# A change to a kernel

A Trainium2 kernel in raw Bass. Each change is traced through the code before it is run; then its result is given, and at the end why.

## The inputs

From the reference program:

~~~python
D_MODEL = 1024
BATCH = 1
SEQ = 512
DEPTH = 1
NSA_HEADS = 16
NSA_KV_GROUPS = 2
NSA_HEADS_PER_GROUP = NSA_HEADS // NSA_KV_GROUPS
NSA_HEAD_DIM = 64
CMP_BLOCK = 32
CMP_STRIDE = 16
CMP_HIDDEN = 256
SLC_BLOCK = 64
SLC_TOPN = 16
WINDOW = 512
Q_BLOCK = 128
ROPE_THETA = 500000.0
ROPE_DIM = NSA_HEAD_DIM // 4
FORCED_SCORE = 1.0e4
RET_HEADS = 8
RET_KEY_DIM = 64
RET_VAL_DIM = 128
RET_CHUNK = 128
RET_ROPE_THETA = 10000.0
D_FF = 2816
EPS = 1e-6
GN_EPS = 1e-5
NEG_INF = -1e30
NSA_Q_W = NSA_HEADS * NSA_HEAD_DIM
NSA_KV_W = NSA_KV_GROUPS * NSA_HEAD_DIM
NSA_GATE_W = 3 * NSA_HEADS
RET_QK_W = RET_HEADS * RET_KEY_DIM
RET_V_W = RET_HEADS * RET_VAL_DIM
IN_WIDTHS = (NSA_Q_W, NSA_KV_W, NSA_KV_W, NSA_KV_W, NSA_KV_W, NSA_KV_W, NSA_KV_W,
             NSA_GATE_W, RET_QK_W, RET_QK_W, RET_V_W, RET_V_W, 2 * D_MODEL)
D_IN = sum(IN_WIDTHS)
CHUNK = 64
SB_HEADS = 8
SB_HEAD_DIM = 64
SB_WIDTH = SB_HEADS * SB_HEAD_DIM
DA_HEADS = 4
DA_HEAD_DIM = 64
N_SUB = 3
NEG = -1e30
def setup_inputs(seed=0):
    out = dict(first_inputs(seed))
    for name, value in second_inputs(seed + 1).items():
        if name != "x":
            out[name + "_2"] = value
    return out
def setup_inputs(seed=0):
    import zlib
    import numpy as np
    out = dict(_drawn_inputs(seed))
    spreads = {}
    factors = {'ffn1_norm': 5.087,
     'mix_norm': 3.817,
     'cmp_pos_emb': 15.469,
     'ret_gn_gain': 22.806,
     'ffn2_norm': 19.424,
     'final_norm': 7.937,
     'b_ada_2': 3.785,
     'da_lambda_q1_2': 64.0,
     'da_lambda_k1_2': 64.0,
     'da_subln_2': 19.064,
     'norm_pre_2': 4.032,
     'norm_post_2': 4.082,
     'da_lambda_q2_2': 8.0,
     'da_lambda_k2_2': 7.623}
    for name, (base, spread) in spreads.items():
        noise = np.random.default_rng([zlib.crc32(name.encode()), seed]).standard_normal(out[name].shape)
        drawn = base * np.exp(spread * noise) if base else spread * noise
        out[name] = __import__('jax').numpy.asarray(drawn.astype(out[name].dtype))
    for name, factor in factors.items():
        out[name] = (out[name] * factor).astype(out[name].dtype)
    return out
~~~

## The kernel

This version passes the check below. Parts that the changes do not touch are left out, as marked.

~~~python
import math
from contextlib import ExitStack
import numpy as np
import concourse.bass as bass
from concourse import mybir
F32 = mybir.dt.float32
F32R = mybir.dt.float32r
BF16 = mybir.dt.bfloat16
ALU = mybir.AluOpType
ACT = mybir.ActivationFunctionType
AX = mybir.AxisListType
P = 128
T = 512
TB = T // P
D = 1024
KD = D // P
# ... lines 17 to 20 left out
DH = 64
SCALE = DH ** -0.5
N_CMP = (T - 32) // 16 + 1
# ... lines 24 to 70 left out
    def sem(self, name):
        if name not in self.sems:
            self.sems[name] = self.stack.enter_context(self.nc.semaphore(name))
        return self.sems[name]
    def to(self, name, *event, by=1):
        self.count[name] = self.count.get(name, 0) + by
        assert (name, event) not in self.made, (name, event)
        self.made[name, event] = self.count[name]
        return by
    def at(self, name, *event):
        if self.known is None:
            return 1
        return self.known[name, event]
class Kernel:
    def __init__(self, nc, dram, out, known, stack):
        self.nc, self.dram, self.out, self.stack = nc, dram, out, stack
        self.plan, self.n_units, _ = stream_plan()
        self.signals = Signals(nc, stack, known)
        self.sem, self.to, self.at = self.signals.sem, self.signals.to, self.signals.at
# ... lines 90 to 111 left out
        (self.sq, self.ssq, self.tmp), region = place(
            squares, ("sq", [P, 2, T], F32), ("ssq", [P, T], F32), ("tmp", [P, 4, T], F32))
        (self.y1,), _ = place(start + KD * T * 4, ("y_over_hs", [P, KD, T], F32))
        (self.a_s,), behind = place(region, ("ffn_act", [P, 2, KF, T], F32R))
        (self.masks,), _ = place(behind, ("masks", [P, 2, P], F32))
        (ada_w,), _ = place(behind, ("ada_w", [P, 2, ADA_CHUNK], F32))
        self.ada_w, self.ada_acc = (ada_w[:, 0, :], ada_w[:, 1, :], self.sq[:, 1, :]), (self.rs_in, self.ssq)
        self.ps = self.stack.enter_context(nc.psum_tensor("ps", [P, 8, T], F32))
# ... lines 120 to 122 left out
        self.rs, self.eps, self.col_in = self.sq[:, 0, :], self.tiny[:, 14:15], self.coef[:, 6, 0:4]
        (pqr, self.vg, self.gates, self.vr), _ = place(
            region, ("pqr", [P, 20, T], F32), ("vg", [P, TB, 5, DH + 1], F32), ("gates", [P, TB, 54], F32),
            ("vr", [P, TB, D], F32))
# ... lines 127 to 157 left out
        (cxs_k_hi,), _ = place(squares, ("cxs_k_hi", [P, wide], F32R))
        (cxs_k_lo,), _ = place(zone + 4 * T * 4 // 2, ("cxs_k_lo", [P, wide], F32R))
# ... lines 160 to 167 left out
        (self.scratch_n,), _ = place(region + 8 * T * 4, ("rope_scratch", [P, T], F32))
        (self.half_n,), _ = place(region + 11 * T * 4, ("half_of_out", [P, T], F32))
        self.scratch_cmp = self.tmp[:, 2, :]
        self.early_gate = {0: self.ps[:, 0, :], 1: self.ps[:, 4, :], 2: self.pq[:, 9, :], 3: self.pq[:, 10, :]}
        (mix_hi, self.ret_hi, mix_lo_1, self.ret_lo, self.att_hi, self.att_lo, mix_lo_2), _ = place(
            region, ("mix_hi_a", [P, KD, T], F32R), ("ret_hi", [P, KD, T], F32R), ("mix_lo_a", [P, 4, T], F32R),
            ("ret_lo", [P, KD, T], F32R), ("att_hi", [P, KD, T], F32R), ("att_lo", [P, KD, T], F32R),
            ("mix_lo_a_end", [P, 2, T], F32R))
        (mix_lo_3,), _ = place(squares + 5 * T * 4, ("mix_lo_a_tmp", [P, 2, T], F32R))
# ... lines 177 to 184 left out
        (self.sb_work, self.sp_hi, self.sp_lo, self.tri), _ = place(
            parts, ("sb_work", [P, 5 * T // 2], F32), ("sp_hi", [P, 5 * T // 2], F32R),
            ("sp_lo", [P, 5 * T // 2], F32R), ("tri", [P, 2, P], F32R))
# ... lines 188 to 191 left out
        (self.pt_d, self.gained, self.sq_d, self.rstd_d), _ = place(
            parts, ("turned_d", [P, 3 * self.PT_AT + T], F32), ("gained", [P, T], F32), ("sq_d", [P, T], F32),
            ("rstd_d", [P, T], F32))
        self.slopes = self.p2[:, 17, 0:8]
        (self.da_out,), _ = place(region + 8 * T * 4, ("da_out", [P, 2, 4, T], F32R))
        (self.sb_out,), _ = place(region, ("sb_out", [P, 2, 4, T], F32R))
        (gate_b,), _ = place(region + 18 * T * 4, ("gate_b", [P, 4, T], F32))
        (gate_b_end,), _ = place(parts + (3 * self.PT_AT + 4 * T) * 4, ("gate_b_end", [P, T], F32))
        self.gate_b = [gate_b[:, j, :] for j in range(4)] + [self.p2[:, 16, :], gate_b_end[:, :]]
        (mix_b,), _ = place(region + 28 * T * 4, ("mix_b", [P, 2, KD, T], F32R))
        self.mix_parts["b"] = tuple([mix_b[:, part, j, :] for j in range(KD)] for part in range(2))
        (self.y2,), _ = place(region, ("y_over_region", [P, KD, T], F32))
# ... lines 204 to 216 left out
    def act_split(self, g):
# ... lines 218 to 223 left out
        nc.scalar.activation(self.split[:, s, 0, :], self.raw[:, s, :], ACT.Copy).then_inc(self.sem("unit_hi"), 1)
# ... lines 225 to 241 left out
    LATE = ("a.ffn1", "a.in", "a.ffn2")
    POOL_TILES = (1, 3, 5)
# ... lines 244 to 255 stand in the diff
    def pe_mean_square_again(self, n):
# ... lines 257 to 264 stand in the diff
        nc.tensor.matmul(self.ps[:, bank, :], self.ones[:, :], diag, start=True, stop=True).then_inc(
            sem("rstd_rows"), to("rstd_rows", n))
    def dve_diagonal(self, n, column, diag):
        wide = lambda a: a.rearrange("p (a n) -> p a n", a=TB)
# ... lines 269 to 277 stand in the diff
    def act_rs(self, n, out):
        self.nc.scalar.wait_ge(self.sem("rstd_rows"), self.at("rstd_rows", n))
        self.nc.scalar.activation(out, self.ps[:, 7, :], ACT.Copy).then_inc(self.sem("rs"), self.to("rs", n))
    def dve_rstd(self, n, column=None):
        nc, sem, to, at = self.nc, self.sem, self.to, self.at
        column = self.tiny[:, 4:8] if column is None else column
        nc.vector.wait_ge(sem("root"), at("root", n))
        nc.vector.reciprocal(column, self.tiny[:, 0:4]).then_inc(sem("rstd"), to("rstd", n))
        nc.vector.wait_ge(sem("rstd"), at("rstd", n))
        self.dve_diagonal(n, column, self.rs)
    def x_ready(self, e, n, j):
        done = "x_by_pool" if j in self.POOL_TILES else "x_by_dve"
        e.wait_ge(self.sem(done), self.at(done, n, j))
    def act_rstd_again(self, n):
        nc, sem, to, at = self.nc, self.sem, self.to, self.at
        for j in range(KD):
            self.x_ready(nc.scalar, n, j)
            if j >= 4:
                nc.scalar.wait_ge(sem("x_summed"), at("x_summed", n, j - 4))
# ... lines 297 to 303 stand in the diff
            sem("tile_hi"), to("tile_hi", n, j))
    def dve_late_lo(self, n, gain, j):
        nc, sem, to, at = self.nc, self.sem, self.to, self.at
        nc.vector.wait_ge(sem("tile_hi"), at("tile_hi", n, j))
        nc.vector.scalar_tensor_tensor(self.hs[:, 1, j, :], self.x[:, j, :], gain[:, j:j + 1],
                                       self.hs[:, 0, j, :].bitcast(F32), ALU.mult, ALU.subtract).then_inc(
# ... lines 310 to 320 stand in the diff
        nc.scalar.wait_ge(sem("two_roots"), at("two_roots", "inverse", n))
        nc.scalar.activation(self.small[:, 0:4], self.tiny[:, 4:8], ACT.Sqrt).then_inc(sem("root"), to("root", n))
        nc.scalar.wait_ge(sem("two_roots"), at("two_roots", "square", n))
        self.act_root(after, self.tiny[:, 8:12], self.small[:, 4:8])
    def dve_two_roots(self, n, after):
        nc, sem, to, at = self.nc, self.sem, self.to, self.at
        mean, inverse, both = (self.tiny[:, k:k + 4] for k in (0, 4, 8))
        first, root, second, product = (self.small[:, k:k + 4] for k in (0, 4, 8, 12))
        nc.vector.wait_ge(sem("mean_square"), at("mean_square", n))
        nc.vector.tensor_scalar(mean, self.ps[:, 4:8, 0], 1.0 / D, EPS, ALU.mult, ALU.add).then_inc(
            sem("two_roots"), to("two_roots", "mean", n))
        nc.vector.wait_ge(sem("two_roots"), at("two_roots", "mean", n))
# ... lines 333 to 339 stand in the diff
        nc.vector.wait_ge(sem("rstd"), at("rstd", after))
        nc.vector.tensor_tensor(product, first, second, ALU.mult).then_inc(sem("two_roots"), to("two_roots", "product", n))
        nc.vector.wait_ge(sem("two_roots"), at("two_roots", "product", n))
        self.dve_diagonal(after, product, self.sq[:, 0, :])
        self.dve_diagonal(n, first, self.sq[:, 1, :])
        nc.vector.wait_ge(sem("rstd_rows"), at("rstd_rows", after))
    def dve_normed_x(self, n, gain):
        self.nc.vector.wait_ge(self.sem("rstd_rows"), self.at("rstd_rows", "a.final"))
# ... lines 348 to 350 left out
                                                                             self.to("x_normed", n, j))
    def dve_normed_to_hs(self, n, gain, rs, shift):
# ... lines 353 to 359 stand in the diff
        scale(0)
# ... lines 361 to 369 stand in the diff
        nc.vector.scalar_tensor_tensor(lo, src, shift[:, j:j + 1], hi.bitcast(F32), ALU.add, ALU.subtract).then_inc(
            sem("tile_lo"), to("tile_lo", n, j))
# ... lines 372 to 378 stand in the diff
    def act_hs(self, n, src_of, shift):
        nc, sem, to, at = self.nc, self.sem, self.to, self.at
        hi = self.h_parts[0]
# ... lines 382 to 388 stand in the diff
                i = nc.scalar.activation(hi[:, j, :], src, ACT.Copy)
            else:
                i = nc.scalar.activation(hi[:, j, :], src, ACT.Identity, bias=shift[:, j:j + 1])
            i.then_inc(sem("tile_hi"), to("tile_hi", n, j))
# ... lines 393 to 399 stand in the diff
        nc.tensor.wait_ge(sem("unit_lo"), g + 2)
        for j in range(KD):
            ready(j)
            hi, lo = parts(j)
            for u in range(2):
                mm = self.three_passes(self.ps[:, u, :], slice(j * P, (j + 1) * P), hi, lo, (g + u) % RING, j == 0,
# ... lines 406 to 410 left out
    def pe_ffn(self, pre, in_front=None, hook=None):
        nc, sem, to, at = self.nc, self.sem, self.to, self.at
        late = pre in self.LATE
# ... lines 414 to 417 left out
        for t, u, g in self.units(pre + ".up"):
# ... lines 419 to 422 left out
            elif in_front:
                nc.tensor.wait_ge(sem("resid"), at("resid", in_front, 4 + u))
# ... lines 425 to 431 left out
            if late and g == first + 1:
                self.pe_mean_square(pre)
            if late and g == first + 2:
                self.pe_rows(pre, 7, self.rs)
            if hook:
                hook(pre, t, u)
        for t, u, g in self.units(pre + ".down"):
            mt, part = u // 3, u % 3
            if part == 0 and t == 0:
                nc.tensor.wait_ge(sem(free[mt % 2]), at(free[mt % 2], pre, last, mt // 2))
# ... lines 442 to 447 stand in the diff
                    nc.tensor.wait_ge(sem("act_lo"), at("act_lo", pre, (k0 + j) // 2, (k0 + j) % 2))
                mm = self.three_passes(self.ps[:, mt, :], slice(j * P, (j + 1) * P), self.a_s[:, 0, k0 + j, :],
                                       self.a_s[:, 1, k0 + j, :], g % RING, k0 + j == 0, k0 + j == KF - 1)
            mm.then_inc(sem("unit_used"), 1)
    def act_ffn(self, pre, residual):
        nc, sem, to, at = self.nc, self.sem, self.to, self.at
        late = pre in self.LATE
# ... lines 455 to 457 left out
        for t, u, g in self.units(pre + ".up"):
# ... lines 459 to 461 left out
            if late and g == first:
# ... lines 463 to 465 left out
                self.act_rs(pre, self.rs)
# ... lines 467 to 470 left out
            if u % 2 == 0:
# ... lines 472 to 477 left out
                gate = self.tmp[:, f, :] if late else self.ps[:, u, :]
                nc.scalar.activation(self.tmp[:, f, :], gate, ACT.Silu).then_inc(sem("silu"), to("silu", pre, t, f))
            else:
                nc.scalar.wait_ge(sem("act_mul"), at("act_mul", pre, t, f))
                nc.scalar.activation(self.a_s[:, 0, 2 * t + f, :], self.tmp[:, 2 + f, :], ACT.Copy).then_inc(
# ... lines 483 to 490 left out
    def dve_ffn(self, pre, residual, hook=None):
        nc, sem, to, at = self.nc, self.sem, self.to, self.at
        late = pre in self.LATE
        if late:
            self.dve_rstd(pre)
            nc.vector.wait_ge(sem("rs"), at("rs", pre))
        for t, u, g in self.units(pre + ".up"):
            f = u // 2
            if u % 2 == 0:
                if late:
# ... lines 501 to 503 left out
                    nc.vector.tensor_tensor(self.tmp[:, f, :], self.ps[:, u, :], self.rs, ALU.mult).then_inc(
# ... lines 505 to 512 left out
            if late:
                up = self.tmp[:, 2 + f, :]
                nc.vector.tensor_tensor(up, self.ps[:, u, :], self.rs, ALU.mult).then_inc(
# ... lines 516 to 518 left out
            nc.vector.tensor_tensor(self.tmp[:, 2 + f, :], up, self.tmp[:, f, :], ALU.mult).then_inc(
# ... lines 520 to 537 left out
    NORM_AFTER = {"a.ffn1": "a.in", "a.out": "a.ffn2", "a.ffn2": "a.final", "b.ffn1": "b.post1", "b.out": "b.post2",
                  "b.ffn2": "b.end"}
    def dve_clear_ssq(self, stage):
        n = self.NORM_AFTER[stage]
        self.nc.vector.memset(self.ssq[:, :], 0.0).then_inc(self.sem("ssq"), self.to("ssq", n, -1))
        if n == "a.final":
            self.nc.vector.memset(self.tmp[:, 2, :], 0.0).then_inc(self.sem("ssq_gained"), self.to("ssq_gained", n, -1))
    def dve_into_ssq(self, n, j):
        nc, sem, to, at = self.nc, self.sem, self.to, self.at
# ... lines 547 to 550 left out
        nc.vector.tensor_tensor(self.ssq[:, :], self.ssq[:, :], self.sq[:, j % 2, :], ALU.add).then_inc(
            sem("ssq"), to("ssq", n, j))
    def act_square(self, n, j, src):
        nc, sem, to, at = self.nc, self.sem, self.to, self.at
        if j >= 2:
            nc.scalar.wait_ge(sem("ssq"), at("ssq", n, j - 2))
        nc.scalar.activation(self.sq[:, j % 2, :], src, ACT.Square).then_inc(sem("squared"), to("squared", n, j))
    def act_square_residual(self, gain=None):
        def residual(stage, j, bank, g):
            nc, sem, to, at = self.nc, self.sem, self.to, self.at
            n = self.NORM_AFTER[stage]
            nc.scalar.wait_ge(sem("resid"), at("resid", stage, j))
            self.act_square(n, j, self.x[:, j, :])
            if gain is not None:
                if j >= 2:
                    nc.scalar.wait_ge(sem("ssq_gained"), at("ssq_gained", n, j - 2))
                nc.scalar.activation(self.tmp[:, j % 2, :], self.x[:, j, :], ACT.Square,
                                     scale=gain[:, j:j + 1]).then_inc(sem("squared_gained"), to("squared_gained", n, j))
# ... lines 569 to 572 left out
    def act_late_residual(self, gain):
        def residual(stage, j, bank, g):
            n = self.NORM_AFTER[stage]
            self.nc.scalar.wait_ge(self.sem("resid"), self.at("resid", stage, j))
# ... lines 577 to 579 left out
    def dve_add_residual(self, scale, late=None, gained=False):
        def residual(stage, j, bank):
            nc, sem, to, at = self.nc, self.sem, self.to, self.at
            n = self.NORM_AFTER[stage]
            nc.vector.scalar_tensor_tensor(self.x[:, j, :], self.ps[:, bank, :], scale, self.x[:, j, :], ALU.mult,
                                           ALU.add).then_inc(sem("resid"), to("resid", stage, j))
# ... lines 586 to 588 left out
            if gained and j < KD - 1:
                nc.vector.wait_ge(sem("squared_gained"), at("squared_gained", n, j))
                nc.vector.wait_ge(sem("ssq_gained"), at("ssq_gained", n, j - 1))
                nc.vector.tensor_tensor(self.tmp[:, 2, :], self.tmp[:, 2, :], self.tmp[:, j % 2, :], ALU.add).then_inc(
                    sem("ssq_gained"), to("ssq_gained", n, j))
        return residual
    def dve_keep_output(self, y, coef):
        def residual(stage, j, bank):
            n = self.NORM_AFTER[stage]
            self.nc.vector.wait_ge(self.sem("squared"), self.at("squared", n, j))
            self.nc.vector.tensor_scalar(y[:, j, :], self.ps[:, bank, :], coef[:, j:j + 1], None, ALU.mult).then_inc(
                self.sem("resid"), self.to("resid", stage, j))
            self.dve_into_ssq(n, j)
        return residual
    def dve_add_normed(self, n, y, post):
        nc, sem, to, at = self.nc, self.sem, self.to, self.at
        self.dve_rstd(post)
        nc.vector.wait_ge(sem("rstd_rows"), at("rstd_rows", post))
        def scale(j):
# ... lines 608 to 618 left out
        nc, sem, to, at = self.nc, self.sem, self.to, self.at
# ... lines 620 to 623 left out
    def pe_fm_tile(self, g, bank, src, k_from=0, k_n=KD, ready=None):
# ... lines 625 to 630 left out
    def pe_fm_project(self, name, n):
        nc, sem, to, at = self.nc, self.sem, self.to, self.at
# ... lines 633 to 635 left out
        for t, u, g in self.units(name):
# ... lines 637 to 641 left out
            elif late:
                nc.tensor.wait_ge(sem("resid"), at("resid", "a.ffn1", 4 + u))
# ... lines 644 to 650 left out
        nc, sem, to, at = self.nc, self.sem, self.to, self.at
# ... lines 652 to 661 left out
        nc, sem, to, at = self.nc, self.sem, self.to, self.at
        if late:
            self.dve_rstd("a.in", self.col_in)
            nc.vector.wait_ge(sem("rs"), at("rs", "a.in"))
# ... lines 666 to 676 left out
        nc, sem, to, at = self.nc, self.sem, self.to, self.at
# ... lines 678 to 703 left out
        nc, sem, to, at = self.nc, self.sem, self.to, self.at
# ... lines 705 to 723 left out
        nc, sem, to, at = self.nc, self.sem, self.to, self.at
# ... lines 725 to 749 left out
        nc, sem, at = self.nc, self.sem, self.at
# ... lines 751 to 768 left out
        nc, sem, to, at = self.nc, self.sem, self.to, self.at
# ... lines 770 to 788 left out
        nc, sem = self.nc, self.sem
# ... lines 790 to 799 left out
    def pe_rope(self, tag, x, perm, bank, n=T):
# ... lines 801 to 805 left out
    def dve_rope(self, tag, out, sin, bank, scratch, n=T):
        nc, sem, to, at = self.nc, self.sem, self.to, self.at
# ... lines 808 to 820 left out
    def pe_ret_rope(self, i, z, bank=7):
        self.pe_rope(("ret", i, z), self.pr[:, i + 4 * z, :], self.perm_r[:, :], bank)
    def pe_ret_first_rope(self):
        nc, sem, at = self.nc, self.sem, self.at
# ... lines 825 to 830 left out
        nc, sem, at = self.nc, self.sem, self.at
# ... lines 832 to 846 left out
        nc, sem, to, at = self.nc, self.sem, self.to, self.at
# ... lines 848 to 865 left out
        nc, sem, to, at = self.nc, self.sem, self.to, self.at
# ... lines 867 to 878 left out
    def pe_ret_turn(self, h, bank=7):
        nc, sem, to, at = self.nc, self.sem, self.to, self.at
# ... lines 881 to 885 left out
        nc, sem, at = self.nc, self.sem, self.at
# ... lines 887 to 907 left out
        nc, sem, at = self.nc, self.sem, self.at
# ... lines 909 to 912 left out
        nc, sem, at = self.nc, self.sem, self.at
# ... lines 914 to 921 left out
        nc, sem, to, at = self.nc, self.sem, self.to, self.at
# ... lines 923 to 941 left out
        nc, sem, to, at = self.nc, self.sem, self.to, self.at
# ... lines 943 to 947 left out
        nc, sem, to, at = self.nc, self.sem, self.to, self.at
# ... lines 949 to 963 left out
        nc, sem, to, at = self.nc, self.sem, self.to, self.at
# ... lines 965 to 974 left out
        nc, sem, to, at = self.nc, self.sem, self.to, self.at
# ... lines 976 to 991 left out
        nc, sem, to, at = self.nc, self.sem, self.to, self.at
# ... lines 993 to 1001 left out
    def dve_ret_rope(self, i, z, bank=7):
# ... lines 1003 to 1014 left out
        nc, sem, at = self.nc, self.sem, self.at
# ... lines 1016 to 1020 left out
        nc, sem, to, at = self.nc, self.sem, self.to, self.at
# ... lines 1022 to 1024 left out
        nc, sem, to, at = self.nc, self.sem, self.to, self.at
# ... lines 1026 to 1028 left out
        nc, sem, to, at = self.nc, self.sem, self.to, self.at
# ... lines 1030 to 1044 left out
        nc, sem, to, at = self.nc, self.sem, self.to, self.at
# ... lines 1046 to 1048 left out
        nc, sem, to, at = self.nc, self.sem, self.to, self.at
# ... lines 1050 to 1164 left out
    def pe_cmp_unit(self, kv, part, g):
# ... lines 1166 to 1169 left out
        hi, lo = (a.rearrange("p (l c) -> p l c", c=2 * N_CMP) for a in self.cxs[kv])
# ... lines 1171 to 1227 left out
    def act_split_q(self, e, src, q_parts, z, scale=1.0):
        nc, sem, to = self.nc, self.sem, self.to
        for r in range(2):
            i = nc.scalar.activation(q_parts[64 * r:64 * r + 64, z, r, :], src[64 * r:64 * r + 64, :], ACT.Copy,
                                     scale=scale)
# ... lines 1233 to 1314 left out
    def pe_n_values(self, p):
# ... lines 1316 to 1328 left out
        for b in range(TB):
            half = b % 2
# ... lines 1331 to 1422 left out
    def act_cmp_turn(self, t):
# ... lines 1424 to 1427 left out
        nc.scalar.activation(self.pct[:, :], self.ps[:, self.turn_bank("w", t), 0:2 * P], ACT.Copy).then_inc(
# ... lines 1429 to 1453 left out
    def act_n_exps(self, p, banks):
        nc, sem, to, at = self.nc, self.sem, self.to, self.at
        for i in banks:
# ... lines 1457 to 1460 left out
            for kind, b, col in self.SCORE_BANKS[i]:
                n, k, dst = (b + 1) * P, self.ORDER[b] + kind, self.PROB_AT[b]
                e = nc.scalar.activation(self.prob_n[:, kind, dst:dst + n], self.ps[:, i, col:col + n], ACT.Exp,
                                         bias=self.small[:, k:k + 1], scale=-1.0, accum_out=self.small[:, 8 + k:9 + k])
# ... lines 1465 to 1471 left out
    def act_n_half(self, p):
# ... lines 1473 to 1476 left out
        nc.scalar.activation(self.half_n[0:64, :], self.ps[64:128, 7, :], ACT.Copy).then_inc(
            sem("half_n"), to("half_n", p))
    def dve_n_out(self, p):
        nc, sem, to, at = self.nc, self.sem, self.to, self.at
        t, g = p // 2, p % 2
        nc.vector.wait_ge(sem("half_n"), at("half_n", p))
        nc.vector.tensor_tensor(self.pq[64 * g:64 * g + 64, t, :], self.ps[0:64, 7, :], self.half_n[0:64, :],
                                ALU.add).then_inc(sem("out_kept"), to("out_kept", p))
# ... lines 1485 to 1548 left out
    def dve_n_turned(self, p, i):
        nc, sem, to, at = self.nc, self.sem, self.to, self.at
        nc.vector.wait_ge(sem("turned_n"), at("turned_n", p, i))
        for dst, src in self.n_turned_copies(p, i):
            c = nc.vector.tensor_copy(dst, src)
        c.then_inc(sem("turned_dve"), to("turned_dve", p, i))
    def dve_nsa(self):
        nc, sem, to, at = self.nc, self.sem, self.to, self.at
        self.dve_cmp_scores(0)
        self.dve_cmp_gated(0)
        for p in range(self.N_STEPS):
            t, g, ahead = p // 2, p % 2, p < self.N_STEPS - 1
# ... lines 1561 to 1566 stand in the diff
            if ahead:
# ... lines 1568 to 1575 stand in the diff
            if g == 0 and t < 7:
                self.dve_split_q(("n", t + 1), self.q_rope(t + 1), self.q_parts_n, (t + 1) % 2)
            if g == 1 and t < 7:
# ... lines 1579 to 1584 left out
        self.dve_n_out(15)
# ... lines 1586 to 1593 left out
    SB_OUT_BANK = (7, 3)
    def sb_group(self, m, off, n):
        return self.ps[:, self.SB_BANK[m % 2] + off // T, 0:n]
    def pe_sb_score(self, m, a):
# ... lines 1598 to 1600 left out
        mm(out, self.k_hi_b[:, 2 * z + r, k], self.q_parts_b[:, z, r, q], start=a != 3, stop=False, skip_group_check=True)
        mm(out, self.k_lo_b[:, 2 * z + r, k], self.q_parts_b[:, z, r, q], start=False, stop=False, skip_group_check=True)
        return mm(out[:, 0:P], self.strict_bf[:, :], self.ident_bf[:, :], start=False, stop=False, skip_group_check=True)
# ... lines 1604 to 1652 left out
    def act_softplus(self, m):
# ... lines 1654 to 1660 left out
        for a, off, n in self.SB_GROUPS:
            w = self.sb_work[:, off:off + n]
            nc.scalar.wait_ge(sem("sb_abs"), at("sb_abs", m, a))
            nc.scalar.activation(w, w, ACT.Exp, scale=-1.0).then_inc(sem("sb_exp"), to("sb_exp", m, a))
        for a, off, n in self.SB_GROUPS:
            w = self.sb_work[:, off:off + n]
            nc.scalar.wait_ge(sem("sb_exp"), at("sb_exp", m, a))
            nc.scalar.activation(w, w, ACT.Ln, bias=1.0).then_inc(sem("sb_ln"), to("sb_ln", m, a))
    def act_sb_ahead(self, t, u):
# ... lines 1670 to 1676 left out
        if (t, u) == (0, 2):
# ... lines 1678 to 1680 left out
            nc.scalar.activation(self.distance[:, :], self.p2[:, 16, :], ACT.Copy).then_inc(
# ... lines 1682 to 1717 left out
    def dve_sb_keep(self, t):
        nc, sem, to, at = self.nc, self.sem, self.to, self.at
        hi, lo, out = self.sb_out[:, 1, t, :], self.sb_out[:, 0, t, :], self.ps[:, self.SB_OUT_BANK[t % 2], :]
# ... lines 1721 to 1723 left out
        nc.vector.tensor_tensor(lo, out, hi.bitcast(F32), ALU.subtract).then_inc(sem("sb_lo"), to("sb_lo", t))
# ... lines 1725 to 1743 left out
    def pool_sb_lo(self, m):
        nc, sem, to, at = self.nc, self.sem, self.to, self.at
        for a, off, n in self.SB_GROUPS:
            w, hi, lo = (x[:, off:off + n] for x in (self.sb_work, self.sp_hi, self.sp_lo))
            nc.gpsimd.wait_ge(sem("sp_hi"), at("sp_hi", m, a))
            nc.gpsimd.tensor_tensor(lo, w, hi.bitcast(F32), ALU.subtract).then_inc(sem("sp_lo"), to("sp_lo", m, a))
# ... lines 1750 to 1869 left out
    def act_d_exps(self, t, banks):
        nc, sem, to, at = self.nc, self.sem, self.to, self.at
        for i in banks:
# ... lines 1873 to 1878 left out
            for r, b, col in self.SCORE_BANKS[i]:
                n, k, dst = (b + 1) * P, self.ORDER[b] + r, self.PROB_AT[b]
                e = nc.scalar.activation(self.prob_d[:, r, dst:dst + n], self.ps[:, self.D_SCORE_BANKS[i], col:col + n], ACT.Exp,
                                         bias=self.small[:, k:k + 1], scale=-1.0, accum_out=self.small[:, 8 + k:9 + k])
# ... lines 1883 to 1894 left out
    def act_d_rstd(self, t):
# ... lines 1896 to 1899 left out
        nc.scalar.activation(self.rstd_d[:, :], self.d_turn_bank("s", t), ACT.Ln, bias=self.slopes[:, 7:8]).then_inc(
            sem("da_log"), to("da_log", t))
        nc.scalar.wait_ge(sem("da_log"), at("da_log", t))
        nc.scalar.activation(self.rstd_d[:, :], self.rstd_d[:, :], ACT.Exp, scale=-0.5).then_inc(
            sem("da_rstd"), to("da_rstd", t))
    def act_d_hi(self, t):
        nc, sem, to, at = self.nc, self.sem, self.to, self.at
        nc.scalar.wait_ge(sem("da_gained"), at("da_gained", t))
        nc.scalar.activation(self.da_out[:, 0, t, :], self.gained[:, :], ACT.Copy).then_inc(
# ... lines 1909 to 1982 left out
    def dve_d_maxima(self, t, part):
        nc, sem, to, at = self.nc, self.sem, self.to, self.at
        ps, m = self.ps, lambda k: self.small[:, k:k + 2]
        nc.vector.wait_ge(sem("da_scored"), at("da_scored", t, (1, 3, 4)[part]))
        if part == 0:
            i = nc.vector.tensor_reduce(m(0), ps[:, 4:6, :], AX.X, ALU.min)
        elif part == 1:
            nc.vector.tensor_reduce(m(4), ps[:, 6:8, 0:384], AX.X, ALU.min)
            i = nc.vector.tensor_reduce(m(2), ps[:, 6:8, 384:512], AX.X, ALU.min)
        else:
            i = nc.vector.tensor_reduce(m(6), ps[:, 0, :].rearrange("p (a n) -> p a n", a=2), AX.X, ALU.min)
        i.then_inc(sem("da_max"), to("da_max", t, part))
# ... lines 1995 to 2024 left out
    def dve_split_k_own(self, e, src, z):
        nc, sem, to, at = self.nc, self.sem, self.to, self.at
        nc.vector.wait_ge(sem("k_hi"), at("k_hi", *e))
        for r in range(2):
            own = slice(64 * r, 64 * r + 64)
            i = nc.vector.tensor_tensor(self.k_lo_b[own, 2 * z + r, :], src[own, :],
# ... lines 2031 to 2048 left out
    def dve_differential(self):
        self.dve_d_maxima(0, 0)
        self.dve_d_maxima(0, 1)
        self.dve_sb_keep(3)
        self.dve_d_maxima(0, 2)
        for part in range(3):
            self.dve_d_coef(0, part)
        for part in range(3):
# ... lines 2057 to 2068 stand in the diff
                self.dve_d_maxima(t + 1, 1)
                self.dve_d_coef(t + 1, 0)
                self.dve_d_maxima(t + 1, 2)
# ... lines 2072 to 2081 left out
    def dve_d_turned(self, t):
        nc, sem, to, at = self.nc, self.sem, self.to, self.at
        nc.vector.wait_ge(sem("da_turned"), at("da_turned", t, 1))
        for dst, src in self.d_turned_copies(t, 1):
            i = nc.vector.tensor_copy(dst, src)
        i.then_inc(sem("da_turned_dve"), to("da_turned_dve", t, 1))
# ... lines 2088 to 2101 left out
    def act_merge(self):
        nc, sem, to, at = self.nc, self.sem, self.to, self.at
        nc.scalar.preload_act_table(ACT.Sigmoid)
        for tile, part, g in self.units("a.merge"):
            self.act_split(g + LOOKAHEAD)
            if part < 2:
                nc.scalar.wait_ge(sem("merge_scaled"), at("merge_scaled", tile, part))
                nc.scalar.activation(self.tmp[:, part, :], self.tmp[:, part, :], ACT.Sigmoid).then_inc(
# ... lines 2110 to 2113 left out
    def dve_merge(self):
        nc, sem, to, at = self.nc, self.sem, self.to, self.at
        for tile, part, g in self.units("a.merge"):
            nc.vector.wait_ge(sem("unit_used"), g + 1)
            if part < 2:
                if tile > 0:
                    nc.vector.wait_ge(sem("mixed"), at("mixed", "a", tile - 1))
                nc.vector.tensor_tensor(self.tmp[:, part, :], self.ps[:, part, :], self.rs_in[:, :], ALU.mult).then_inc(
# ... lines 2122 to 2131 left out
    def dve_mix(self, block, tile, one, other):
        nc, sem, to, at = self.nc, self.sem, self.to, self.at
        mixed = self.sq[:, tile % 2, :]
        hi, lo = (x[tile] for x in self.mix_parts[block])
# ... lines 2136 to 2138 left out
        nc.vector.tensor_tensor(lo, mixed, hi.bitcast(F32), ALU.subtract).then_inc(sem("tile_lo"), to("tile_lo", block, tile))
    def act_mix_hi(self, block, tile):
        nc, sem, to, at = self.nc, self.sem, self.to, self.at
        nc.scalar.wait_ge(sem("mixed"), at("mixed", block, tile))
        nc.scalar.activation(self.mix_parts[block][0][tile], self.sq[:, tile % 2, :], ACT.Copy).then_inc(
# ... lines 2144 to 2167 left out
    def act_merge_b(self):
# ... lines 2169 to 2174 left out
        for (kind, tile, z), (t, u, g) in zip(MERGE_B, self.units("b.merge")):
            self.act_split(g + LOOKAHEAD)
            if kind == "gate":
# ... lines 2178 to 2180 left out
                nc.scalar.activation(self.tmp[:, z, :], self.ps[:, self.B_GATE_BANKS[z], :], ACT.Sigmoid).then_inc(
# ... lines 2182 to 2184 left out
        nc.scalar.preload_act_table(ACT.Sqrt)
# ... lines 2186 to 2194 left out
    def pe_project_out(self, name):
        nc, sem, at = self.nc, self.sem, self.at
        block = name[0]
        hi, lo = self.mix_parts[block]
# ... lines 2199 to 2202 left out
        self.pe_first_pair(self.plan[name]["unit"],
                           lambda j: nc.tensor.wait_ge(sem("tile_lo"), at("tile_lo", block, j)), lambda j: (hi[j], lo[j]))
        for t, u, g in self.units(name):
            if t == 0 and u < 2:
                continue
            if t > 0:
# ... lines 2209 to 2214 stand in the diff
    def act_project_out(self, name, residual):
        for t, u, g in self.units(name):
# ... lines 2217 to 2225 left out
    def sp_start(self):
# ... lines 2227 to 2236 left out
        for dst, src in ((self.b_ada[:, :], d["b_ada"]), (self.c_silu[:, :], d["c"]),
                         (self.lam[:, 0:4, :].rearrange("p a n -> p (a n)"),
                          d["lam"].unsqueeze(0).to_broadcast([P, 256])),
                         (self.masks[:, 0, :], d["causal"]), (self.masks[:, 1, :], d["strict"])):
            nc.sync.dma_start(dst, src).then_inc(self.sem("constants"), 16)
# ... lines 2242 to 2282 left out
    def dve_setup(self):
# ... lines 2284 to 2291 left out
        nc.vector.tensor_reduce(self.tiny[:, 0:2], self.lam[:, 4:6, :], AX.X, ALU.add).then_inc(
            sem("lam"), to("lam", "sums"))
        nc.vector.wait_ge(sem("lam"), at("lam", "exp"))
        nc.vector.scalar_tensor_tensor(self.neg_lam[:, :], self.tiny[:, 3:4], -LAMBDA_INIT, self.tiny[:, 2:3], ALU.add,
                                       ALU.subtract)
    def act_setup(self):
        nc, sem, to, at = self.nc, self.sem, self.to, self.at
        nc.scalar.wait_ge(sem("lam"), at("lam", "sums"))
        nc.scalar.activation(self.tiny[:, 2:4], self.tiny[:, 0:2], ACT.Exp).then_inc(sem("lam"), to("lam", "exp"))
    def shift(self, s):
        return self.mod[:, 3 * s * KD:(3 * s + 1) * KD]
    def dve_modulation(self, *stages):
        nc, sem, to, at = self.nc, self.sem, self.to, self.at
        nc.vector.wait_ge(sem("ada_out"), ADA_N if 2 in stages else ADA_HALF)
        for s in stages:
            _, scale, gate = (self.mod[:, (3 * s + j) * KD:(3 * s + j + 1) * KD] for j in range(3))
            nc.vector.scalar_tensor_tensor(self.coef[:, s, :], scale, 1.0, self.vec(5 + s), ALU.add, ALU.mult)
# ... lines 2309 to 2315 left out
    def tensor(self):
# ... lines 2317 to 2325 left out
        self.pe_merge()
        self.pe_project_out("a.out")
# ... lines 2328 to 2340 stand in the diff
        self.pe_differential()
# ... lines 2342 to 2352 stand in the diff
        tile = self.tmp_at
        self.act_start()
        self.act_ffn("a.ffn1", self.act_late_residual(self.vec(1)))
# ... lines 2356 to 2372 left out
        self.act_ffn("a.ffn2", self.act_square_residual(self.vec(4)))
        self.act_two_roots("a.final", "b.ffn1")
        self.act_hs("b.ffn1", tile, self.shift(0))
# ... lines 2376 to 2378 left out
        self.act_hs("b.in", tile, self.shift(1))
# ... lines 2380 to 2390 left out
    def vector(self):
# ... lines 2392 to 2425 left out
        nc.vector.wait_ge(sem("rstd_rows"), at("rstd_rows", "b.ffn2"))
# ... lines 2427 to 2498 left out
def shape_constants():
    f = np.float32
    p, t = np.arange(P), np.arange(T)
    def rope_table(rot, theta, pos):
        half, d = rot // 2, p % DH
# ... lines 2504 to 2508 left out
        src = np.where(d < half, p + half, np.where(d < rot, p - half, p))
# ... lines 2510 to 2516 left out
    cc, cs, _ = rope_table(DH // 4, 500000.0, ends)
# ... lines 2518 to 2542 left out
def lay_out(a):
# ... lines 2544 to 2585 left out
    both = np.concatenate([tiles(a["w_branch_sb_2"][0]), tiles(a["w_branch_da_2"][0])], axis=2)
# ... lines 2587 to 2625 left out
~~~

## The check

Each version is built for the chip and then run in the instruction-level simulator with its race detector on. The run must end, and the outputs must be finite and agree with the reference within bounds. A version can fail by a data race, a semaphore race, a deadlock, NaN or inf, wrong values, a read of memory that it has not written, or a refusal by the build. The simulator fills memory that was never written with NaN and refuses most reads of bytes that still belong to an earlier tile.

## Change 1, to the kernel above

~~~diff
--- before.py
+++ after.py
@@ -244,12 +244,24 @@
     def pe_columns(self, src, bank, col, start, stop):
         for b in range(TB):
             mm = self.nc.tensor.matmul(self.ps[:, bank + b, col:col + 1], src[:, b * P:(b + 1) * P], self.ones[:, 0:1],
-                                       start=start, stop=stop)
+                                       start=start, stop=stop, skip_group_check=True)
         return mm
-    def pe_mean_square(self, n):
-        nc, sem, to, at = self.nc, self.sem, self.to, self.at
+    def pe_hold(self, n, bank=5):
+        half = T // 2
+        for _ in range(n):
+            self.nc.tensor.matmul(self.ps[:, bank, half:T].rearrange("p (a n) -> p a n", n=P), self.ident_bf[:, :],
+                                  self.ident_bf[:, :].unsqueeze(1).to_broadcast([P, 2, P]), start=True, stop=True)
+    def pe_sums_ahead(self, n):
+        nc, sem, at = self.nc, self.sem, self.at
         nc.tensor.wait_ge(sem("ssq"), at("ssq", n, KD - 2))
         self.pe_columns(self.ssq, 4, 0, True, False)
+        if n == "a.final":
+            nc.tensor.wait_ge(sem("ssq_gained"), at("ssq_gained", n, KD - 2))
+            self.pe_columns(self.tmp[:, 2, :], 4, 1, False, False)
+    def pe_mean_square(self, n):
+        nc, sem, to, at = self.nc, self.sem, self.to, self.at
+        if n in self.LATE:
+            self.pe_sums_ahead(n)
         nc.tensor.wait_ge(sem("squared"), at("squared", n, KD - 1))
         self.pe_columns(self.sq[:, (KD - 1) % 2, :], 4, 0, False, True).then_inc(
             sem("mean_square"), to("mean_square", n))
@@ -257,8 +269,14 @@
         nc, sem, to, at = self.nc, self.sem, self.to, self.at
         for j in range(KD):
             nc.tensor.wait_ge(sem("x_squared"), at("x_squared", n, j))
-            self.pe_columns(self.tmp[:, j % 4, :], 0, 0, j == 0, j == KD - 1).then_inc(
-                sem("x_summed"), to("x_summed", n, j))
+            nc.tensor.matmul(self.ps[:, 0, :], self.ones[:, :], self.tmp[:, j % 4, :], start=j == 0,
+                             stop=j == KD - 1).then_inc(sem("x_summed"), to("x_summed", n, j))
+        self.pe_hold(3)
+        nc.tensor.wait_ge(sem("rs"), at("rs", n))
+        for b in range(TB):
+            mm = nc.tensor.matmul(self.ps[:, 1, b:b + 1], self.sq[:, 1, b * P:(b + 1) * P], self.ones[:, 0:1], start=True,
+                                  stop=True)
+        mm.then_inc(sem("mean_square"), to("mean_square", n))
     def pe_rows(self, n, bank, diag):
         nc, sem, to, at = self.nc, self.sem, self.to, self.at
         nc.tensor.wait_ge(sem("diagonal"), at("diagonal", n))
@@ -269,9 +287,9 @@
         self.nc.vector.tensor_tensor(wide(diag), self.ident[:, :].unsqueeze(1).to_broadcast([P, TB, P]),
                                      column.unsqueeze(2).to_broadcast([P, TB, P]), ALU.mult).then_inc(
             self.sem("diagonal"), self.to("diagonal", n))
-    def act_root(self, n, square, out):
+    def act_root(self, n, square, out, scale=1.0 / D):
         nc, sem, to = self.nc, self.sem, self.to
-        nc.scalar.activation(out, square, ACT.Sqrt, bias=self.eps, scale=1.0 / D).then_inc(sem("root"), to("root", n))
+        nc.scalar.activation(out, square, ACT.Sqrt, bias=self.eps, scale=scale).then_inc(sem("root"), to("root", n))
     def act_rstd(self, n):
         self.nc.scalar.wait_ge(self.sem("mean_square"), self.at("mean_square", n))
         self.act_root(n, self.ps[:, 4:8, 0], self.tiny[:, 0:4])
@@ -297,7 +315,9 @@
             nc.scalar.activation(self.tmp[:, j % 4, :], self.x[:, j, :], ACT.Square).then_inc(
                 sem("x_squared"), to("x_squared", n, j))
         nc.scalar.wait_ge(sem("x_summed"), at("x_summed", n, KD - 1))
-        self.act_root(n, self.ps[:, 0:4, 0], self.tiny[:, 0:4])
+        nc.scalar.activation(self.sq[:, 1, :], self.ps[:, 0, :], ACT.Copy).then_inc(sem("rs"), to("rs", n))
+        nc.scalar.wait_ge(sem("mean_square"), at("mean_square", n))
+        self.act_root(n, self.ps[:, 1, 0:4], self.tiny[:, 0:4], 1.0 / (D * P))
     def act_late_hi(self, n, gain, j):
         nc, sem, to = self.nc, self.sem, self.to
         nc.scalar.activation(self.hs[:, 0, j, :], self.x[:, j, :], ACT.Copy, scale=gain[:, j:j + 1]).then_inc(
@@ -310,11 +330,8 @@
             sem("hs_late"), to("hs_late", n, j))
     def pe_mean_square_gained(self, n):
         nc, sem, to, at = self.nc, self.sem, self.to, self.at
-        nc.tensor.wait_ge(sem("ssq_gained"), at("ssq_gained", n, KD - 2))
-        nc.tensor.wait_ge(sem("resid"), at("resid", "a.ffn2", KD - 1))
-        self.pe_columns(self.tmp[:, 2, :], 0, 0, True, False)
         nc.tensor.wait_ge(sem("squared_gained"), at("squared_gained", n, KD - 1))
-        self.pe_columns(self.tmp[:, (KD - 1) % 2, :], 0, 0, False, True).then_inc(
+        self.pe_columns(self.tmp[:, (KD - 1) % 2, :], 4, 1, False, True).then_inc(
             sem("mean_square_gained"), to("mean_square_gained", n))
     def act_two_roots(self, n, after):
         nc, sem, to, at = self.nc, self.sem, self.to, self.at
@@ -333,7 +350,7 @@
         nc.vector.reciprocal(inverse, mean).then_inc(sem("two_roots"), to("two_roots", "inverse", n))
         nc.vector.wait_ge(sem("two_roots"), at("two_roots", "inverse", n))
         nc.vector.wait_ge(sem("mean_square_gained"), at("mean_square_gained", n))
-        nc.vector.tensor_tensor(both, self.ps[:, 0:4, 0], inverse, ALU.mult).then_inc(
+        nc.vector.tensor_tensor(both, self.ps[:, 4:8, 1], inverse, ALU.mult).then_inc(
             sem("two_roots"), to("two_roots", "square", n))
         nc.vector.wait_ge(sem("root"), at("root", after))
         nc.vector.reciprocal(second, root).then_inc(sem("rstd"), to("rstd", after))
@@ -353,7 +370,7 @@
         nc, sem, to, at = self.nc, self.sem, self.to, self.at
         def scale(j):
             if j >= 4:
-                lo = ("tile_lo", "hs_odd")[j % 2]
+                lo = self.hs_lo_by(j - 4)
                 nc.vector.wait_ge(sem(lo), at(lo, n, j - 4))
             nc.vector.scalar_tensor_tensor(self.tmp[:, j % 4, :], self.x[:, j, :], gain[:, j:j + 1], rs,
                                            ALU.mult, ALU.mult).then_inc(sem("scaled"), to("scaled", n, j))
@@ -361,9 +378,11 @@
         for j in range(KD):
             if j + 1 < KD:
                 scale(j + 1)
-            if j % 2 == 0:
-                self.dve_hs_even(n, j, self.tmp[:, j % 4, :], shift)
-    def dve_hs_even(self, n, j, src, shift):
+            if j not in self.POOL_TILES:
+                self.dve_hs_lo(n, j, self.tmp[:, j % 4, :], shift)
+    def hs_lo_by(self, j):
+        return "hs_odd" if j in self.POOL_TILES else "tile_lo"
+    def dve_hs_lo(self, n, j, src, shift):
         nc, sem, to, at = self.nc, self.sem, self.to, self.at
         hi, lo = (h[:, j, :] for h in self.h_parts)
         nc.vector.wait_ge(sem("tile_hi"), at("tile_hi", n, j))
@@ -372,7 +391,7 @@
     def pool_hs_odd(self, n, src_of):
         nc, sem, to, at = self.nc, self.sem, self.to, self.at
         his, los = self.h_parts
-        for j in range(1, KD, 2):
+        for j in self.POOL_TILES:
             nc.gpsimd.wait_ge(sem("tile_hi"), at("tile_hi", n, j))
             nc.gpsimd.tensor_tensor(los[:, j, :], src_of(j), his[:, j, :].bitcast(F32),
                                     ALU.subtract).then_inc(sem("hs_odd"), to("hs_odd", n, j))
@@ -382,7 +401,7 @@
         for j in range(KD):
             src = src_of(j)
             nc.scalar.wait_ge(sem("scaled"), at("scaled", n, j))
-            if j % 2 == 1:
+            if j in self.POOL_TILES:
                 nc.scalar.activation(src, src, ACT.Identity, bias=shift[:, j:j + 1]).then_inc(
                     sem("shifted"), to("shifted", n, j))
                 nc.scalar.wait_ge(sem("shifted"), at("shifted", n, j))
@@ -393,7 +412,7 @@
     def tmp_at(self, j):
         return self.tmp[:, j % 4, :]
     def pe_hs_ready(self, n, j):
-        lo = "hs_late" if n in self.LATE else ("tile_lo", "hs_odd")[j % 2]
+        lo = "hs_late" if n in self.LATE else self.hs_lo_by(j)
         self.nc.tensor.wait_ge(self.sem(lo), self.at(lo, n, j))
     def pe_first_pair(self, g, ready, parts):
         nc, sem = self.nc, self.sem
@@ -442,6 +461,8 @@
             if part == 0 and t > 0:
                 nc.tensor.wait_ge(sem("resid"), at("resid", pre, (t - 1) * 4 + mt))
             nc.tensor.wait_ge(sem("unit_lo"), g + 1)
+            if t == 1 and u == 11 and self.NORM_AFTER[pre] not in self.LATE:
+                self.pe_sums_ahead(self.NORM_AFTER[pre])
             k0 = sum(DOWN_TILES[:part])
             for j in range(DOWN_TILES[part]):
                 if t == 0 and mt == 0:
@@ -1561,6 +1582,8 @@
             self.dve_n_turned(p, 1)
             if ahead:
                 self.dve_n_maxima(p + 1, 0)
+            if p > 0:
+                self.dve_n_out(p - 1)
             if g == 0 and t < 7:
                 self.dve_q_sin(t + 1)
             self.dve_n_turned(p, 3)
@@ -1568,8 +1591,6 @@
                 self.dve_n_coef(p + 1, 0)
             if g == 0 and t < 7:
                 self.dve_q_rope(t + 1)
-            if p > 0:
-                self.dve_n_out(p - 1)
             if ahead:
                 self.dve_n_maxima(p + 1, 1)
                 self.dve_n_maxima(p + 1, 2)
@@ -2057,12 +2078,12 @@
             self.dve_d_mix(0, part)
         self.dve_split_qk_d(1)
         for t in range(4):
+            self.dve_d_turned(t)
+            if t < 3:
+                self.dve_d_maxima(t + 1, 0)
             if t == 1:
                 self.dve_split_qk_d(3)
                 self.dve_d_slope(3)
-            self.dve_d_turned(t)
-            if t < 3:
-                self.dve_d_maxima(t + 1, 0)
             if t > 0:
                 self.dve_d_norm(t - 1)
             if t < 3:
@@ -2209,6 +2230,8 @@
                 nc.tensor.wait_ge(sem("resid"), at("resid", name, u))
             nc.tensor.wait_ge(sem("unit_lo"), g + 1)
             for j in range(KD):
+                if name == "b.out" and t == 1 and u == 3 and j == KD - 2:
+                    self.pe_sums_ahead("b.post2")
                 mm = self.three_passes(self.ps[:, u, :], slice(j * P, (j + 1) * P), hi[j], lo[j], g % RING, j == 0,
                                        j == KD - 1)
             mm.then_inc(sem("unit_used"), 1)
@@ -2328,13 +2351,19 @@
         self.pe_ffn("a.ffn2", "a.out", hook=self.pe_ada)
         self.pe_mean_square("a.final")
         self.pe_mean_square_gained("a.final")
+        self.pe_hold(14)
         self.pe_rows("b.ffn1", 7, self.sq[:, 0, :])
         self.pe_rows("a.final", 6, self.sq[:, 1, :])
+        self.pe_hold(4)
         self.pe_ffn("b.ffn1", hook=self.pe_ada)
         self.pe_mean_square("b.post1")
+        self.pe_hold(9)
         self.pe_rows("b.post1", 7, self.rs)
+        self.pe_hold(18)
         self.pe_mean_square_again("b.in")
+        self.pe_hold(9)
         self.pe_rows("b.in", 6, self.rs)
+        self.pe_hold(16)
         self.pe_fm_project("b.in.fm", "b.in")
         self.pe_tm_project("b.in.tm", 512)
         self.pe_stick_breaking()
@@ -2342,11 +2371,16 @@
         self.pe_merge_b()
         self.pe_project_out("b.out")
         self.pe_mean_square("b.post2")
+        self.pe_hold(9)
         self.pe_rows("b.post2", 7, self.rs)
+        self.pe_hold(18)
         self.pe_mean_square_again("b.ffn2")
+        self.pe_hold(9)
         self.pe_rows("b.ffn2", 6, self.rs)
+        self.pe_hold(16)
         self.pe_ffn("b.ffn2")
         self.pe_mean_square("b.end")
+        self.pe_hold(9)
         self.pe_rows("b.end", 7, self.rs)
     def scalar(self):
         nc, sem, at = self.nc, self.sem, self.at
~~~

### Trace

1. Hunks in the diff's order:
- `pe_columns` gains `skip_group_check=True`. New `pe_hold` writes `ps[:, 5, 256:512]` from `ident_bf`. New `pe_sums_ahead` writes banks 4..7, column 0, plus column 1 for `a.final`.
- `pe_mean_square_again`: full-width sum in bank 0, holds in bank 5, a wait on `rs`, then four columns in bank 1 and an inc of `mean_square`.
- `act_root` gains a scale. `act_rstd_again` copies bank 0 to `sq[:, 1, :]` and reads `ps[:, 1, 0:4]`.
- The gained sum moves from banks 0..3, column 0, to banks 4..7, column 1. `dve_two_roots` reads it there.
- `hs` low parts: Pool does tiles 1, 3, 5 and DVE the rest.
- `pe_sums_ahead` is called in FFN down (t=1, u=11) and in `b.out` (t=1, u=3, j=6).
- `dve_n_out(p-1)` moves earlier, and `dve_d_turned` with maxima moves before `dve_split_qk_d(3)`.
- `tensor()` gains holds of 14, 4, 9, 18, 9, 16 and more.

2. Arithmetic of the new second norm. `ones.T @ tmp`, summed over j=0..7, puts the sum over all 1024 features in every partition of bank 0. The copy in `sq[:, 1, :]`, used as lhsT for block b with `ones[:, 0:1]`, sums 128 equal rows, giving 128 times the sum per token. `1.0 / (D * P)` undoes both factors. Columns b=0..3 in bank 1 each use `start=True`. That clears bits, not data, so columns 0..2 survive. The values close.

3. Order in that chain. ACT waits for `x_summed` 7, copies, then increments `rs`. PE waits for `rs`, writes bank 1, and increments `mean_square` on the last matmul. ACT waits for that and reads. The Trainium skill states that matmuls complete in program order, so the last increment covers all four. The event names `("rs", n)` and `("mean_square", n)` for `b.in` and `b.ffn2` have no other printed producer. `sq[:, 1, :]` was last read by PE for the previous norm, which precedes the x chain through `mean_square` and `rstd_rows`. Nothing cyclic appears.

4. Do two accumulation groups in one bank destroy each other? For `a.final`, `pe_columns(self.ssq, 4, 0, True, False)` clears banks 4..7 and sets column 0. `pe_columns(self.tmp[:, 2, :], 4, 1, False, False)` finds column 1 clear and overwrites. The later `start=False` pair accumulates onto both. No `pe_hold` stands between the ahead part and the final part, because the holds follow `pe_mean_square_gained`. The sums are correct.

5. Can the ahead waits deadlock? Tile j=6 is t=1, mt=2, finished by unit u=8. PE waits for `ssq` 6 at u=11, after issuing u=8. In `b.out`, tile 6 is t=1, u=2, and PE waits inside u=3. Of PE, both producers need only earlier `unit_used` counts. The split look-ahead lines are left out, but their ring distance gives no printed cycle.

6. Tile division. With POOL_TILES (1, 3, 5), tile 7 takes the ACT branch that puts the shift directly in `hi`. DVE computes `(src + shift) - hi` and increments `tile_lo` 7. PE waits through `hs_lo_by(7)` = `tile_lo`. For `scale(7)` the wait is on j-4=3, which is `hs_odd`, and `pool_hs_odd` still produces it. Tile 0 gives `tile_lo` before `scale(4)`. All eight tiles have one producer and a matching wait.

7. DVE reorders. `dve_n_out(p-1)` waits for `half_n` p-1 and now stands before `dve_n_turned(p, 3)`. Whether PE needs that copy before finishing the values of p-1 is in lines left out. `dve_d_turned(1)` and the maxima for t=2 do not name the t=3 split. Both stay open but without printed evidence of a fault.

8. `pe_hold` operands: stationary `ident_bf` [128,128], moving [128,2,128] broadcast, output 256 fp32 columns in one bank, which is legal. The writer of `ident_bf` is left out.

9. What does bank 5 hold while `pe_hold` writes it? The order for `b.post1` is `self.pe_mean_square("b.post1")`, then `self.pe_hold(9)`, then `self.pe_rows("b.post1", 7, self.rs)`. The last column matmul increments `mean_square`. On ACT, `act_rstd` waits for exactly that and reads `self.ps[:, 4:8, 0]`, which includes bank 5, on all 128 partitions. PE has no wait before the nine holds; the first wait after them is `diagonal` inside `pe_rows`. So nine matmuls write bank 5, columns 256..511, while ACT reads bank 5, column 0.

10. Does the half-bank split close this? The bytes are disjoint, 0..3 against 1024..2047 of the bank. The Trainium skill's PSUM page states that two engines on one bank and quadrant at once collide even at disjoint columns, with error status and bad reads, and says to guard by bank. Nothing orders the read and the holds, so the split closes only a byte overlap.

11. The same shape repeats. At `a.final`, DVE's `tensor_scalar(mean, self.ps[:, 4:8, 0], ...)` is released by `mean_square`, while PE goes on to write column 1 of banks 4..7, waiting only for `squared_gained` 7. The old code wrote banks 0..3 there. Then `pe_hold(14)` meets DVE's read of `ps[:, 4:8, 1]`. `b.post2` and `b.end` repeat the pattern of step 9. In `pe_mean_square_again` the hold is harmless, since ACT reads bank 0.

12. Weighing. Values, bits, tile ownership and event names close. The open items include the early `dve_n_out` and the writer of `ident_bf`, both turning on unprinted lines. The unordered use of bank 5, and of banks 4..7 at `a.final`, is on the printed path of every schedule and is met first at `a.final`. The forecast is a PSUM bank conflict. The doubt is whether the detector judges by bank or by bytes; judged by bytes, the change would probably pass.

Verdict before the run: it fails with a data race (chance of passing: 42 in 100).

### Result

The version failed with a data race.

~~~text
PsumBankConflict: PSUM bank conflict (core 0): DVE READ(ps) and the earlier PE WRITE(ps) both use PSUM bank 4, partitions 0-31, and nothing orders them: the earlier instruction is PE instruction #6379 and engine DVE is only synchronized with PE instructions through #6378.
Prior Instruction I-8597 :  PE Matmult wait:S[squared_gained]>=8 out=[dt.float32@ps_set+2049:[[4096, 128], [1, 1]]] in=[dt.float32@ones_53_set:[[128, 128], [1, 1]], dt.float32@tmp_69_set+512:[[2048, 128], [1, 128]]] start_tensor_calc=False stop_tensor_calc=True tile_size=(128, 128) tile_position=(0, 0) 
Current Instruction I-16595 : DVE TensorScalarPtr wait:S[mean_square]>=4 out=[dt.float32@tiny_64_set:[[16, 128], [1, 4]]] in=[dt.float32@ps_set+2048:[[4096, 128], [512, 4]], 0.0009765625, 0.000001] op0=AluOpType.mult reverse0=False op1=AluOpType.add reverse1=False apply_transpose=False is_tensor_scalar_addr=False is_scalar_tensor_tensor=False is_tensor_tensor_scan=False negate_second_output=False  update:S[two_roots]++1
~~~

## Trying a fix

Step 11 found it. PE #6379 is the gained sum's bank 4, column 1 matmul (`ps` offset 2049, `squared_gained` >= 8); the DVE `mean` read from offset 2048 is synchronized only through #6378. Step 9's holds need the same cure: no write to banks 4..7 while sums are read.

~~~diff
--- before.py
+++ after.py
@@ -344,4 +344,5 @@
         mean, inverse, both = (self.tiny[:, k:k + 4] for k in (0, 4, 8))
         first, root, second, product = (self.small[:, k:k + 4] for k in (0, 4, 8, 12))
+        nc.vector.wait_ge(sem("mean_square_gained"), at("mean_square_gained", n))
         nc.vector.wait_ge(sem("mean_square"), at("mean_square", n))
         nc.vector.tensor_scalar(mean, self.ps[:, 4:8, 0], 1.0 / D, EPS, ALU.mult, ALU.add).then_inc(
@@ -350,5 +351,4 @@
         nc.vector.reciprocal(inverse, mean).then_inc(sem("two_roots"), to("two_roots", "inverse", n))
         nc.vector.wait_ge(sem("two_roots"), at("two_roots", "inverse", n))
-        nc.vector.wait_ge(sem("mean_square_gained"), at("mean_square_gained", n))
         nc.vector.tensor_tensor(both, self.ps[:, 4:8, 1], inverse, ALU.mult).then_inc(
             sem("two_roots"), to("two_roots", "square", n))
@@ -2352,5 +2352,5 @@
         self.pe_mean_square("a.final")
         self.pe_mean_square_gained("a.final")
-        self.pe_hold(14)
+        self.pe_hold(14, 0)
         self.pe_rows("b.ffn1", 7, self.sq[:, 0, :])
         self.pe_rows("a.final", 6, self.sq[:, 1, :])
@@ -2358,5 +2358,5 @@
         self.pe_ffn("b.ffn1", hook=self.pe_ada)
         self.pe_mean_square("b.post1")
-        self.pe_hold(9)
+        self.pe_hold(9, 0)
         self.pe_rows("b.post1", 7, self.rs)
         self.pe_hold(18)
@@ -2372,5 +2372,5 @@
         self.pe_project_out("b.out")
         self.pe_mean_square("b.post2")
-        self.pe_hold(9)
+        self.pe_hold(9, 0)
         self.pe_rows("b.post2", 7, self.rs)
         self.pe_hold(18)
@@ -2381,5 +2381,5 @@
         self.pe_ffn("b.ffn2")
         self.pe_mean_square("b.end")
-        self.pe_hold(9)
+        self.pe_hold(9, 0)
         self.pe_rows("b.end", 7, self.rs)
     def scalar(self):
~~~

DVE now reads the sums only after both columns are complete. The four holds behind a mean square use bank 0, whose last tile, 4, was consumed before `ssq` 6, which PE has awaited. The hold inside `pe_mean_square_again` stays in bank 5, because ACT reads bank 0 there. No wait is cyclic: `squared_gained` 7 needs only earlier DVE residual work. The remaining risk is a second fault in the left-out lines, such as the early `dve_n_out`; a pass is likelier than not. Chance of passing: 79 in 100.

The patched version passed the check.

The pass confirms, in the simulator and not on a chip, that the patched order satisfies the check. It cures the fault and keeps every hold, four of them now in bank 0, and both sums in banks 4..7. It gives up the overlap of DVE's `mean` and its first reciprocal with the gained sum. No run tested the bank 0 hunks alone. That bank 0 is free at `a.final` follows from printed lines: PE has awaited `ssq_gained` 6, which DVE increments after `resid` 6. For the other three moved holds, the calls that choose the residual code are in left-out lines, so there the passing run stands in for that step.

## Why change 1 failed

The message and the Trainium skill's PSUM page give the rule that decides the case: conflicts count per bank and 32-partition quadrant, not per byte. Before the change the same DVE read stood under the same wait, but the gained sums went to banks 0..3.

A chip could be harmed too (not run): the skill page measured a TensorE write with a VectorE read at disjoint columns raising `PSUM_COLLISION` and mostly giving wrong data, if the two overlap in time.

The trace in hindsight. The forecast was right. Step 11 decided it, and step 12 correctly placed the first meeting at `a.final`.

Steps 9 and 10 named a second fault, the nine holds in bank 5 against ACT's read of `self.ps[:, 4:8, 0]`. The failing run stopped earlier, so it did not report this. The patched version lacks it, because the holds that could meet these reads now write bank 0.

The message settles step 12's doubt: the detector judges by bank and partitions. Steps 7 and 8 left `dve_n_out` and the writer of `ident_bf` to left-out lines, and step 5 the look-ahead; the passing simulator run settles them for the check only.

To carry over. When a PSUM result or filler matmul moves to another bank, list every ACT or DVE access to that bank in the same 32-partition quadrants and check that it is ordered against the new PE writes, before or after them, even at disjoint columns. An increment on the first sum does not cover a second sum issued afterwards into the same banks.
